# Ordering of the gated-recurrence score-map reads on VectorE against the PE key transposes that share their PSUM banks

A Trainium2 kernel in raw Bass, reviewed for correctness before it was run.

## The reference

~~~python
import jax
import jax.numpy as jnp
from jax import lax
import numpy as np
D_MODEL = 1024
BATCH = 1
SEQ = 512
DEPTH = 2
GRID_W = 64
CTX_LEN = 256
HEAD_DIM = 64
N_GROUPS = 4
GROUP_WIDTH = D_MODEL // N_GROUPS
MIX_WIDTH = N_GROUPS * GROUP_WIDTH
N_HEADS = GROUP_WIDTH // HEAD_DIM
N_KV_HEADS = N_HEADS // 2
KV_WIDTH = N_KV_HEADS * HEAD_DIM
WIN = 128
BLOCK = 128
NA_ROWS = 8
NA_COLS = 16
HGRN_CHUNK = 64
D_FF = 256 * ((8 * D_MODEL // 3 + 255) // 256)
CONV_W = 3
ROPE_BASE = 10000.0
ALPHA = (2 * DEPTH) ** 0.25
BETA = (8 * DEPTH) ** -0.25
EPS = 1e-6
IN_SPLIT = (GROUP_WIDTH, KV_WIDTH, KV_WIDTH,
            GROUP_WIDTH, KV_WIDTH, KV_WIDTH,
            GROUP_WIDTH, GROUP_WIDTH, GROUP_WIDTH, GROUP_WIDTH, GROUP_WIDTH,
            GROUP_WIDTH, GROUP_WIDTH, GROUP_WIDTH)
IN_WIDTH = sum(IN_SPLIT)
kernel_name = 'hybrid_parallel_groups_dit_block'
def _layer_norm(x, g, b):
    xf = x.astype(jnp.float32)
    mu = jnp.mean(xf, -1, keepdims=True)
    var = jnp.mean(jnp.square(xf - mu), -1, keepdims=True)
    return ((xf - mu) * lax.rsqrt(var + EPS) * g + b).astype(x.dtype)
def _rms_norm(x, g):
    xf = x.astype(jnp.float32)
    return (xf * lax.rsqrt(jnp.mean(jnp.square(xf), -1, keepdims=True) + EPS) * g).astype(x.dtype)
def _heads(a):
    return a.reshape(a.shape[0], a.shape[1], -1, HEAD_DIM)
def _split_cols(p):
    return jnp.split(p, np.cumsum(IN_SPLIT)[:-1].tolist(), axis=-1)
def _axial_rope_tables(n):
    t = jnp.arange(n)
    pos = jnp.stack([t // GRID_W, t % GRID_W], -1).astype(jnp.float32)
    n_freq = HEAD_DIM // 4
    inv = ROPE_BASE ** (-jnp.arange(n_freq, dtype=jnp.float32) / n_freq)
    ang = pos[:, :, None] * inv
    return jnp.cos(ang), jnp.sin(ang)
def _rope2d(x, cos, sin):
    B, S, H, D = x.shape
    xa = x.reshape(B, S, H, 2, 2, D // 4)
    x1, x2 = xa[..., 0, :], xa[..., 1, :]
    cs, sn = cos[:, None], sin[:, None]
    out = jnp.stack([x1 * cs - x2 * sn, x2 * cs + x1 * sn], axis=-2)
    return out.reshape(B, S, H, D).astype(x.dtype)
def _dense_attn(q, k, v, sink=None):
    B, T, H, dh = q.shape
    kvh = k.shape[2]
    g = H // kvh
    n_k = k.shape[1]
    s = jnp.einsum('btkgd,bskd->bkgts', q.reshape(B, T, kvh, g, dh), k).astype(jnp.float32) * dh ** -0.5
    if sink is not None:
        s = jnp.concatenate([s, jnp.broadcast_to(sink.astype(jnp.float32).reshape(1, kvh, g, 1, 1), (B, kvh, g, T, 1))], -1)
    p = jax.nn.softmax(s, -1)[..., :n_k].astype(v.dtype)
    return jnp.einsum('bkgts,bskd->btkgd', p, v).reshape(B, T, H * dh)
def _window_attn_latent(q, k, v, k_ctx, v_ctx, sink):
    B, S, H, dh = q.shape
    kvh = k.shape[2]
    g = H // kvh
    nb = S // BLOCK
    n_ctx = k_ctx.shape[1]
    qb = q.reshape(B, nb, BLOCK, kvh, g, dh)
    def band(a):
        ap = jnp.pad(a, ((0, 0), (WIN, WIN), (0, 0), (0, 0))).reshape(B, nb + 2, BLOCK, kvh, dh)
        return jnp.concatenate([ap[:, :-2], ap[:, 1:-1], ap[:, 2:]], axis=2)
    kb, vb = band(k), band(v)
    qpos = jnp.arange(nb)[:, None] * BLOCK + jnp.arange(BLOCK)[None]
    kpos = jnp.arange(nb)[:, None] * BLOCK - WIN + jnp.arange(3 * BLOCK)[None]
    kp = kpos[:, None, :]
    valid = (jnp.abs(qpos[:, :, None] - kp) <= WIN) & (kp >= 0) & (kp < S)
    scale = dh ** -0.5
    s_loc = jnp.einsum('bnqkgd,bnjkd->bkgnqj', qb, kb).astype(jnp.float32) * scale
    s_loc = jnp.where(valid, s_loc, -jnp.inf)
    s_ctx = jnp.einsum('bnqkgd,bckd->bkgnqc', qb, k_ctx).astype(jnp.float32) * scale
    s_sink = jnp.broadcast_to(sink.astype(jnp.float32).reshape(1, kvh, g, 1, 1, 1), (B, kvh, g, nb, BLOCK, 1))
    p = jax.nn.softmax(jnp.concatenate([s_loc, s_ctx, s_sink], -1), axis=-1).astype(v.dtype)
    n_loc = 3 * BLOCK
    o = (jnp.einsum('bkgnqj,bnjkd->bnqkgd', p[..., :n_loc], vb)
         + jnp.einsum('bkgnqc,bckd->bnqkgd', p[..., n_loc:n_loc + n_ctx], v_ctx))
    return o.reshape(B, S, H * dh)
def _global_attn_latent(q, k, v, k_ctx, v_ctx):
    B, S, H, dh = q.shape
    kvh = k.shape[2]
    g = H // kvh
    nb = S // BLOCK
    qb = q.reshape(B, nb, BLOCK, kvh, g, dh).transpose(1, 0, 2, 3, 4, 5)
    k_all = jnp.concatenate([k, k_ctx], 1)
    v_all = jnp.concatenate([v, v_ctx], 1)
    scale = dh ** -0.5
    def one_block(q_blk):
        s = jnp.einsum('bqkgd,bskd->bkgqs', q_blk, k_all).astype(jnp.float32) * scale
        p = jax.nn.softmax(s, -1).astype(v_all.dtype)
        return jnp.einsum('bkgqs,bskd->bqkgd', p, v_all)
    o = lax.map(one_block, qb)
    return o.transpose(1, 0, 2, 3, 4, 5).reshape(B, S, H * dh)
def _neigh_attn_latent(q, k, v, k_ctx, v_ctx, rpb):
    B, S, H, dh = q.shape
    rows = S // GRID_W
    kr = min(NA_ROWS, rows)
    qg = q.reshape(B, rows, GRID_W, H, dh)
    kg = k.reshape(B, rows, GRID_W, H, dh)
    vg = v.reshape(B, rows, GRID_W, H, dh)
    r = jnp.arange(rows)
    r0 = jnp.clip(r - kr // 2, 0, rows - kr)
    row_idx = r0[:, None] + jnp.arange(kr)[None]
    k_nb = kg[:, row_idx]
    v_nb = vg[:, row_idx]
    col = jnp.arange(GRID_W)
    c0 = jnp.clip(col - NA_COLS // 2, 0, GRID_W - NA_COLS)
    col_ok = (col[None] >= c0[:, None]) & (col[None] < c0[:, None] + NA_COLS)
    roff = row_idx - r[:, None] + (NA_ROWS - 1)
    coff = jnp.clip(col[None] - col[:, None], -(NA_COLS - 1), NA_COLS - 1) + (NA_COLS - 1)
    bias = rpb[:, roff[:, None, :, None], coff[None, :, None, :]]
    scale = dh ** -0.5
    s_loc = jnp.einsum('brqhd,brjchd->bhrqjc', qg, k_nb).astype(jnp.float32) * scale + bias.astype(jnp.float32)
    s_loc = jnp.where(col_ok[:, None, :], s_loc, -jnp.inf).reshape(B, H, rows, GRID_W, kr * GRID_W)
    s_ctx = jnp.einsum('brqhd,bthd->bhrqt', qg, k_ctx).astype(jnp.float32) * scale
    p = jax.nn.softmax(jnp.concatenate([s_loc, s_ctx], -1), axis=-1).astype(v.dtype)
    n_loc = kr * GRID_W
    p_loc = p[..., :n_loc].reshape(B, H, rows, GRID_W, kr, GRID_W)
    o = (jnp.einsum('bhrqjc,brjchd->brqhd', p_loc, v_nb)
         + jnp.einsum('bhrqt,bthd->brqhd', p[..., n_loc:], v_ctx))
    return o.reshape(B, S, H * dh)
def _hgrn_scan(q, k, v, logf, s0, with_output):
    B, T, H, DK = q.shape
    DV = v.shape[-1]
    L = HGRN_CHUNK
    n = T // L
    tril = jnp.tril(jnp.ones((L, L), dtype=bool))[None, :, :, None, None]
    def chunks(a):
        return a.reshape(B, n, L, H, a.shape[-1]).swapaxes(0, 1)
    def step(s, inp):
        qc, kc, vc, gc = inp
        b = jnp.cumsum(gc, axis=1)
        b_last = b[:, -1]
        s_new = jnp.exp(b_last)[..., None] * s + jnp.einsum('blhk,blhv->bhkv', kc * jnp.exp(b_last[:, None] - b), vc)
        if not with_output:
            return s_new, None
        o_inter = jnp.einsum('blhk,bhkv->blhv', qc * jnp.exp(b), s)
        diff = b[:, :, None] - b[:, None, :]
        dec = jnp.where(tril, jnp.exp(jnp.where(tril, diff, 0.0)), 0.0)
        a = jnp.sum(qc[:, :, None] * kc[:, None, :] * dec, axis=-1)
        o_intra = jnp.einsum('btsh,bshv->bthv', a, vc)
        return s_new, o_inter + o_intra
    s_fin, o = lax.scan(step, s0, (chunks(q), chunks(k), chunks(v), chunks(logf)))
    if with_output:
        o = o.swapaxes(0, 1).reshape(B, T, H, DV)
    return s_fin, o
def _hgrn_mixer(xs, cs, lb, onorm, need_ctx):
    q_x, i_x, zf_fx, zf_bx, g_x = xs
    q_c, i_c, zf_fc, zf_bc, g_c = cs
    B = q_x.shape[0]
    f32 = jnp.float32
    qh_x, ih_x = _heads(jax.nn.silu(q_x.astype(f32))), _heads(i_x.astype(f32))
    qh_c, ih_c = _heads(jax.nn.silu(q_c.astype(f32))), _heads(i_c.astype(f32))
    def gates(zf, lbd):
        f = lbd + (1.0 - lbd) * jax.nn.sigmoid(zf.astype(f32))
        return _heads(1.0 - f), _heads(jnp.log(f))
    outs_x, outs_c = [], []
    for d, (zf_x, zf_c) in enumerate(((zf_fx, zf_fc), (zf_bx, zf_bc))):
        k_x, lf_x = gates(zf_x, lb[d])
        k_c, lf_c = gates(zf_c, lb[d])
        lat = (qh_x, k_x, ih_x, lf_x)
        con = (qh_c, k_c, ih_c, lf_c)
        if d == 1:
            lat = tuple(a[:, ::-1] for a in lat)
            con = tuple(a[:, ::-1] for a in con)
        s0 = jnp.zeros((B, N_HEADS, HEAD_DIM, HEAD_DIM), f32)
        s_ctx, o_ctx = _hgrn_scan(*con, s0, need_ctx)
        _, o_lat = _hgrn_scan(*lat, s_ctx, True)
        if d == 1:
            o_lat = o_lat[:, ::-1]
            if need_ctx:
                o_ctx = o_ctx[:, ::-1]
        outs_x.append(o_lat)
        outs_c.append(o_ctx)
    def readout(o, gate):
        y = _rms_norm(o, onorm.reshape(N_HEADS, HEAD_DIM).astype(f32))
        y = y.reshape(o.shape[0], o.shape[1], GROUP_WIDTH) * jax.nn.silu(gate.astype(f32))
        return y.astype(gate.dtype)
    out_x = readout(outs_x[0] + outs_x[1], g_x)
    out_c = readout(outs_c[0] + outs_c[1], g_c) if need_ctx else None
    return out_x, out_c
def _token_mixers(px, pc, cos, sin, sink, qk_gain, lb, onorm, rpb, need_ctx):
    (qa, ka, va, qb, kb, vb, qc, ic, fcf, fcb, gc, qd, kd, vd) = _split_cols(px)
    (qa_c, ka_c, va_c, qb_c, kb_c, vb_c, qc_c, ic_c, fcf_c, fcb_c, gc_c, qd_c, kd_c, vd_c) = _split_cols(pc)
    ka_c, va_c = _heads(ka_c), _heads(va_c)
    o_a = _window_attn_latent(_rope2d(_heads(qa), cos, sin), _rope2d(_heads(ka), cos, sin), _heads(va), ka_c, va_c, sink)
    nq = lambda a: _rms_norm(_heads(a), qk_gain[0])
    nk = lambda a: _rms_norm(_heads(a), qk_gain[1])
    kb_c, vb_c = nk(kb_c), _heads(vb_c)
    o_b = _global_attn_latent(_rope2d(nq(qb), cos, sin), _rope2d(nk(kb), cos, sin), _heads(vb), kb_c, vb_c)
    o_c, oc_ctx = _hgrn_mixer((qc, ic, fcf, fcb, gc), (qc_c, ic_c, fcf_c, fcb_c, gc_c), lb, onorm, need_ctx)
    kd_c, vd_c = _heads(kd_c), _heads(vd_c)
    o_d = _neigh_attn_latent(_heads(qd), _heads(kd), _heads(vd), kd_c, vd_c, rpb)
    mix_x = jnp.concatenate([o_a, o_b, o_c, o_d], -1)
    mix_c = None
    if need_ctx:
        mix_c = jnp.concatenate([
            _dense_attn(_heads(qa_c), ka_c, va_c, sink),
            _dense_attn(nq(qb_c), kb_c, vb_c),
            oc_ctx,
            _dense_attn(_heads(qd_c), kd_c, vd_c)], -1)
    return mix_x, mix_c
def _conv_ffn(h, w_up, conv_w, conv_b, w_down):
    u = h @ w_up
    up = jnp.pad(u, ((0, 0), (1, 1), (0, 0)))
    u = up[:, :-2] * conv_w[0] + up[:, 1:-1] * conv_w[1] + up[:, 2:] * conv_w[2] + conv_b
    a, v = jnp.split(u, 2, axis=-1)
    return (jax.nn.silu(a) * v) @ w_down
def setup_inputs(seed: int = 0) -> dict:
    key = jax.random.key(seed)
    ks = jax.random.split(key, 19)
    f32 = jnp.float32
    nrm = lambda k, shape, s: jax.random.normal(k, shape, f32) * s
    return {
        'x': nrm(ks[0], (BATCH, SEQ, D_MODEL), 1.0),
        'c': nrm(ks[1], (BATCH, D_MODEL), 1.0),
        'ctx': nrm(ks[2], (BATCH, CTX_LEN, D_MODEL), 1.0),
        'c_ctx': nrm(ks[3], (D_MODEL,), 1.0),
        'w_mod': nrm(ks[4], (DEPTH, D_MODEL, 6 * D_MODEL), 0.5 * D_MODEL ** -0.5),
        'b_mod': nrm(ks[5], (DEPTH, 6 * D_MODEL), 0.02),
        'w_in': nrm(ks[6], (DEPTH, D_MODEL, IN_WIDTH), D_MODEL ** -0.5),
        'w_out': nrm(ks[7], (DEPTH, MIX_WIDTH, D_MODEL), BETA * MIX_WIDTH ** -0.5),
        'ln_g': 1.0 + nrm(ks[8], (DEPTH, 2, D_MODEL), 0.02),
        'ln_b': nrm(ks[9], (DEPTH, 2, D_MODEL), 0.02),
        'attn_sink': nrm(ks[10], (DEPTH, N_HEADS), 1.0),
        'qk_norm': 1.0 + nrm(ks[11], (DEPTH, 2, HEAD_DIM), 0.02),
        'hgrn_lb_logits': nrm(ks[12], (2, DEPTH, GROUP_WIDTH), 1.0),
        'hgrn_onorm': 1.0 + nrm(ks[13], (DEPTH, GROUP_WIDTH), 0.02),
        'na_rpb': nrm(ks[14], (DEPTH, N_HEADS, 2 * NA_ROWS - 1, 2 * NA_COLS - 1), 0.1),
        'ffn_w_up': nrm(ks[15], (DEPTH, D_MODEL, 2 * D_FF), D_MODEL ** -0.5),
        'ffn_conv_w': nrm(ks[16], (DEPTH, CONV_W, 2 * D_FF), CONV_W ** -0.5),
        'ffn_conv_b': nrm(ks[17], (DEPTH, 2 * D_FF), 0.02),
        'ffn_w_down': nrm(ks[18], (DEPTH, D_FF, D_MODEL), BETA * D_FF ** -0.5),
    }
def reference(x, c, ctx, c_ctx, w_mod, b_mod, w_in, w_out, ln_g, ln_b, attn_sink, qk_norm,
              hgrn_lb_logits, hgrn_onorm, na_rpb, ffn_w_up, ffn_conv_w, ffn_conv_b, ffn_w_down):
    cos, sin = _axial_rope_tables(x.shape[1])
    p_lb = jax.nn.softmax(hgrn_lb_logits.astype(jnp.float32), axis=1)
    lb_all = jnp.cumsum(p_lb, axis=1) - p_lb[:, :1]
    s_c = jax.nn.silu(c)
    s_cc = jax.nn.silu(c_ctx)
    h_x, h_c = x, ctx
    for l in range(DEPTH):
        need_ctx = l < DEPTH - 1
        mod_x = (s_c @ w_mod[l] + b_mod[l])[:, None, :]
        mod_c = s_cc @ w_mod[l] + b_mod[l]
        sa_x, ca_x, ga_x, sf_x, cf_x, gf_x = jnp.split(mod_x, 6, axis=-1)
        sa_c, ca_c, ga_c, sf_c, cf_c, gf_c = jnp.split(mod_c, 6, axis=-1)
        px = (h_x * (1.0 + ca_x) + sa_x) @ w_in[l]
        pc = (h_c * (1.0 + ca_c) + sa_c) @ w_in[l]
        mix_x, mix_c = _token_mixers(px, pc, cos, sin, attn_sink[l], qk_norm[l], lb_all[:, l],
                                     hgrn_onorm[l], na_rpb[l], need_ctx)
        h_x = _layer_norm(ALPHA * h_x + ga_x * (mix_x @ w_out[l]), ln_g[l, 0], ln_b[l, 0])
        f_x = _conv_ffn(h_x * (1.0 + cf_x) + sf_x, ffn_w_up[l], ffn_conv_w[l], ffn_conv_b[l], ffn_w_down[l])
        h_x = _layer_norm(ALPHA * h_x + gf_x * f_x, ln_g[l, 1], ln_b[l, 1])
        if need_ctx:
            h_c = _layer_norm(ALPHA * h_c + ga_c * (mix_c @ w_out[l]), ln_g[l, 0], ln_b[l, 0])
            f_c = _conv_ffn(h_c * (1.0 + cf_c) + sf_c, ffn_w_up[l], ffn_conv_w[l], ffn_conv_b[l], ffn_w_down[l])
            h_c = _layer_norm(ALPHA * h_c + gf_c * f_c, ln_g[l, 1], ln_b[l, 1])
    return h_x
_drawn_inputs = setup_inputs
def setup_inputs(seed=0):
    import zlib
    import numpy as np
    out = dict(_drawn_inputs(seed))
    spreads = {}
    factors = {'ctx': 6.257,
     'c_ctx': 2.754,
     'b_mod': 5.721,
     'attn_sink': 64.0,
     'qk_norm': 8.0,
     'hgrn_lb_logits': 8.0,
     'hgrn_onorm': 47.695,
     'na_rpb': 64.0,
     'ffn_conv_b': 8.0}
    for name, (base, spread) in spreads.items():
        noise = np.random.default_rng([zlib.crc32(name.encode()), seed]).standard_normal(out[name].shape)
        drawn = base * np.exp(spread * noise) if base else spread * noise
        out[name] = jnp.asarray(drawn.astype(out[name].dtype))
    for name, factor in factors.items():
        out[name] = (out[name] * factor).astype(out[name].dtype)
    return out
~~~

## The kernel before

This version failed with a data race:

~~~text
PsumBankConflict: PSUM bank conflict (core 0): DVE READ(PS1) and the earlier PE WRITE(PS1) both use PSUM bank 2, partitions 0-31, and nothing orders them: the earlier instruction is PE instruction #1235 and engine DVE is only synchronized with PE instructions through #1234. Two engines may not access one 2048-byte PSUM bank within the same 32-partition quadrant at the same time, reads included and whether or not their bytes overlap (here partitions 0-127 on PE and 0-127 on DVE): the bank is one single-ported RAM per partition and the hardware does not arbitrate. On trn2 the NEFF runs to completion and NRT reports TRAINIUM_NC_ERROR_TYPE_PSUM_COLLISION (NRT_EXEC_COMPLETED_WITH_ERR, code 1004), a colliding read can return corrupted data and a colliding Activation or DVE write is mostly dropped; measured for every pairing of a PE write, an Activation read or write and a DVE read or write in one block, clean across quadrants and across banks. Order the two with a semaphore wait, or put them on different banks. (neuron-cc's scheduler fences such pairs, in a pass concourse does not run; Tile serializes the accesses to each PSUM bank.)
Prior Instruction I-1840 :  PE Matmult out=[dt.float32@PS1_set+448:[[1024, 128], [1, 64]]] in=[dt.float32@CN_set:[[1024, 64], [1, 64]], dt.float32@W_set+5248:[[9984, 64], [1, 128]]] start_tensor_calc=True stop_tensor_calc=True is_transpose=True tile_size=(64, 128) tile_position=(0, 0) 
[cut]
~~~

Parts that the change does not touch are left out, as marked.

~~~python
import concourse.bass as bass
from concourse import mybir
from contextlib import ExitStack
import math
D_MODEL, SEQ, CTX, DEPTH = 1024, 512, 256, 2
P = 128
KT = D_MODEL // P
TOK = SEQ + CTX
NLT, NCT = SEQ // P, CTX // P
NT = NLT + NCT
HEADS, HD = 4, 64
D_FF = 256 * ((8 * D_MODEL // 3 + 255) // 256)
FT = D_FF // P
ALPHA = (2 * DEPTH) ** 0.25
EPS = 1e-6
SCALE = HD ** -0.5
NEG = -1e30
LEVELS = 7
GRID_W, NA_ROWS, NA_COLS = 64, 8, 16
BIAS_ROWS = 2 * NA_ROWS - 2
SLOT = 2048
RING = 3
ACT_LEVELS = 2
COARSE = 2
KDN = 4
DN_GROUPS = -(-FT // KDN)
QA, KVA, QB, KVB, QC, IC, FCF, FCB, GC, QD, KD, VD = range(12)
FEATURE = (QC, FCF, FCB, QD, KD)
LATENT_ONLY = (QA, QB, QC, GC, QD)
MOD_FIRST = 8
EARLY = 5
# ... lines 32 to 38 left out
ORDERS = ((QC, GC, IC, QB, KVB, FCF, FCB, QA, KVA, VD, QD, KD),
          (QC, GC, IC, FCF, FCB, QA, KVA, QB, KVB, VD, QD, KD))
PIECES = 4
UNITS = 4 * NT
# ... lines 43 to 110 left out
USES = uses()
STREAM = list(dict.fromkeys(USES))
SLOT_AT = {key: n for n, key in enumerate(STREAM)}
# ... lines 114 to 127 left out
PLAN = ring_plan()
ENTRY = 2 * TOK + 2 * 512
def hybrid_backbone(nc, weights, x, ctx_in, consts, masks, params, bias_d, ln_rows, kept, out):
    f32, u8 = mybir.dt.float32, mybir.dt.uint8
    f32r = mybir.dt.float32r
    ALU, ACT, AX = mybir.AluOpType, mybir.ActivationFunctionType, mybir.AxisListType.X
    stack = ExitStack()
    starts = {}
    def sb(name, cols, dt=f32):
        starts[name] = -(-nc.sbuf_base // 32) * 32
        return stack.enter_context(nc.sbuf_tensor(name, [P, cols], dt))
    def sem(name):
        return stack.enter_context(nc.semaphore(name))
    with stack:
        H = sb("H", NT * D_MODEL)
        X = sb("X", KT * TOK)
        U = sb("U", 21504)
        W = sb("W", 9984)
        WR = sb("WR", RING * SLOT)
        CN = sb("CN", 1024)
        MK = sb("MK", 2 * LEVELS * 64, u8)
        PR = sb("PR", 1312)
        MOD = sb("MOD", DEPTH * 96)
        SC = sb("SC", 104)
        ST = sb("ST", 4 * 32 + 64 + 64)
        PS = [stack.enter_context(nc.psum_tensor(f"PS{i}", [P, 1024], f32)) for i in range(4)]
        XH = nc.alloc_sbuf_tensor_at("XH", [P, KT * TOK], f32r, offset=starts["X"])
        XL = nc.alloc_sbuf_tensor_at("XL", [P, KT * TOK], f32r, offset=starts["U"] + 4 * FT * TOK)
        EU = nc.alloc_sbuf_tensor_at("EU", [P, 21504], f32r, offset=starts["U"])
        EV = nc.alloc_sbuf_tensor_at("EV", [P, 2 * TOK], f32r, offset=starts["W"] + 4 * 1536)
        EW = nc.alloc_sbuf_tensor_at("EW", [P, 2 * ENTRY], f32r, offset=starts["W"] + 4 * 6656)
        WS = nc.alloc_sbuf_tensor_at("WS", [P, 2 * SLOT], f32r, offset=starts["W"] + 4 * 7680)
        HL = nc.alloc_sbuf_tensor_at("HL", [P, NT * D_MODEL], f32r, offset=starts["H"])
        WL = nc.alloc_sbuf_tensor_at("WL", [P, RING * SLOT], f32r, offset=starts["WR"])
# ... lines 162 to 235 left out
        EX = [W[:, i * 1152:(i + 1) * 1152].rearrange("p (e t) -> p e t", e=9) for i in range(2)]
        QE = [W[:, 2304 + i * 1024:2304 + (i + 1) * 1024] for i in range(2)]
        QL = [q[:, P:].rearrange("p (m t) -> p m t", m=LEVELS) for q in QE]
        KE = [W[:, 4352 + i * 1024:4352 + (i + 1) * 1024].rearrange("p (e t) -> p e t", e=8) for i in range(2)]
        YB = [W[:, 6400 + i * 256:6400 + (i + 1) * 256] for i in range(2)]
        QK = [W[:, 6912 + i * 128:6912 + (i + 1) * 128] for i in range(4)]
        KB = [W[:, 7424 + i * 128:7424 + (i + 1) * 128] for i in range(4)]
        CB = [W[:, 7936 + i * 128:7936 + (i + 1) * 128] for i in range(2)]
        AT = [[W[:, 8192 + (2 * d + i) * 256:8192 + (2 * d + i + 1) * 256].rearrange("p (h t) -> p h t", h=2)
               for i in range(2)] for d in range(2)]
        SS = W[:, 9216:9728].rearrange("p (d b v) -> p d b v", d=2, b=2)
        KDT = [W[:, 9728 + i * 128:9728 + (i + 1) * 128] for i in range(2)]
        osq = W[:, 6656:8192]
        PB = [W[:, i * 1536:(i + 1) * 1536] for i in range(2)]
        PT = [W[:, 3072 + i * 1536:3072 + (i + 1) * 1536] for i in range(2)]
        RB = [W[:, 6144 + i * 256:6144 + (i + 1) * 256] for i in range(2)]
# ... lines 252 to 261 left out
        DEC = ST[:, 216:220]
# ... lines 263 to 325 left out
        maps = sem("maps")
        kdt = sem("kdt")
        kd_in = sem("kd_in")
        fine = sem("fine")
# ... lines 330 to 423 left out
        for l in range(DEPTH):
            for d in range(2):
                order = [NLT + c for c in range(NCT)][::1 - 2 * d] + list(range(NLT))[::1 - 2 * d]
                for step, t in enumerate(order):
                    for b in range(2):
# ... lines 429 to 431 left out
                        u.out = t < NLT or has_ctx(l)
                        u.state = step < NT - 1
                        u.no, u.ns = n_out, n_st
                        n_out += u.out
                        n_st += u.state
                        units.append(u)
        units_of = [[u for u in units if u.l == l] for l in range(DEPTH)]
# ... lines 439 to 472 left out
        SCAN_OUT = 11
# ... lines 474 to 590 left out
        POOL_K = 3
# ... lines 592 to 605 left out
        def unit_end(l):
            us = [u for u in units if u.l <= l]
            return len(us), sum(u.out for u in us), sum(u.state for u in us)
        def mods_done(l):
            return 24 * (l + 1) + (EARLY if has_ctx(l) else 0)
# ... lines 611 to 645 left out
        def _(pe):
# ... lines 647 to 798 left out
            def hgrn(l):
# ... lines 800 to 815 left out
                def turn_keys(u):
                    for hh in range(2):
                        rows = slice(64 * hh, 64 * hh + 64)
                        mm = pe.transpose(turned(u, hh), KE[u.g % 2][rows, 7, :], ident[rows, rows])
                    mm.then_inc(kdt, 1)
                def outputs(u):
                    vslice = ci[:, u.t, u.b * P:(u.b + 1) * P]
                    if u.ns >= 1:
                        pe.wait_ge(s_new, u.ns)
                    if u.no >= 1:
                        pe.wait_ge(o_out, u.no)
                    if u.out:
                        ob = bank(6)
                        pe.wait_ge(atd, u.no + 1)
                        if u.step >= 1:
                            prev = [w for w in us if w.d == u.d and w.b == u.b and w.step == u.step - 1][0]
                            pe.wait_ge(s_new, prev.ns + 1)
                        pe.matmul(ob[:, P:P + 2], QK[u.g % 4], sel, start=True, stop=True)
                        for hh in range(2):
# ... lines 835 to 839 left out
                        mm.then_inc(o_sum, 1)
                    if u.state:
                        pe.wait_ge(kd_in, u.ns + 1)
                        pe.matmul(bank(6)[:, 256:256 + P], KDT[u.ns % 2], vslice, start=True, stop=True).then_inc(kv_sum, 1)
                for i in range(len(us) + 1):
                    if i < len(us):
                        u = us[i]
                        pe.wait_ge(ke, u.g + 1)
                        if i >= 2:
                            if us[i - 2].out:
                                pe.wait_ge(atd, us[i - 2].no + 1)
                            if us[i - 2].state:
                                pe.wait_ge(kd_in, us[i - 2].ns + 1)
                        if u.out:
                            score_maps(u)
                        if u.state:
                            turn_keys(u)
                    if i >= 1:
# ... lines 858 to 1038 left out
        def _(act):
# ... lines 1040 to 1139 left out
            def hgrn(l):
                us = units_of[l]
                act.preload_act_table_set("natural_log_exp_and_others")
                for i in range(-3, len(us)):
# ... lines 1144 to 1148 left out
                    if 0 <= i + 2 < len(us):
# ... lines 1150 to 1154 left out
                        if u.g >= 2 and units[u.g - 2].out:
                            act.wait_ge(qe, units[u.g - 2].no + 1)
                        if u.ns >= 4:
                            act.wait_ge(s_new, u.ns - 3)
                        E, cb = EX[u.g % 2], CB[u.g % 2]
                        if u.out:
# ... lines 1161 to 1173 left out
                    if i >= 0:
                        u = us[i]
                        if u.out:
                            act.wait_ge(fine, u.no + 1)
                        if u.state:
                            act.wait_ge(kdt, u.ns + 1)
                            if u.ns >= 2:
                                act.wait_ge(kv_sum, u.ns - 1)
                            both = PS[1 + u.g % 2].rearrange("p (h c) -> p h c", h=2)[:, :, LEVELS * 64:LEVELS * 64 + 64]
                            act.activation(KDT[u.ns % 2].rearrange("p (h c) -> p h c", h=2), both, ACT.Copy).then_inc(kd_in, 1)
                        if u.out:
                            maps4 = PS[1 + u.g % 2].rearrange("p (h m c) -> p h m c", h=2, c=64)
# ... lines 1186 to 1326 left out
        def _(dve):
# ... lines 1328 to 1430 left out
                                              ALU.add).then_inc(pc_val, 1)
                    if m > 0:
                        low_acts(l, 0)
                    low_acts(l, 1)
                    return
                for k in range(KT + 1):
                    if k < KT:
                        dve.wait_ge(tp_lat, KT * m + k + 1)
                        if k >= 2:
                            dve.wait_ge(x_low, KT * l + k - 1)
                        dve.tensor_scalar(xv[:, k % 2, :], lat_bank(m, k), scale(k, 0), shift(k, 0), ALU.mult,
                                          ALU.add).then_inc(x_val, 1)
                    if with_ctx and k >= 1:
                        dve.wait_ge(tp_ctx, ctx_before[m] + k)
                        if k >= 3:
                            dve.wait_ge(xc_low, k - 2)
                        dve.tensor_scalar(xvc[:, (k - 1) % 2, :], ctx_bank(m, k - 1), scale(k - 1, 1), shift(k - 1, 1),
                                          ALU.mult, ALU.add).then_inc(xc_val, 1)
            def fold_norm(m):
                l, j0, _ = stages[m + 1]
                dve.wait_ge(mod_done, mods_done(l))
                g, b = [lncol[:, m, w, :].unsqueeze(2).broadcast_to([P, KT, 2]) for w in range(2)]
                scale, shift = mod3[:, l, j0 + 8:j0 + 16, :], mod3[:, l, j0:j0 + 8, :]
                step(dve.tensor_tensor(ftmp, scale, b, ALU.mult))
                step(dve.tensor_tensor(shift, shift, ftmp, ALU.add))
                dve.tensor_tensor(scale, scale, g, ALU.mult).then_inc(folded, 1)
            def square_heads(j):
                if j.slot not in (QB, KVB):
                    return
                heads = 4 if j.slot == QB else 2
                dve.wait_ge(job_act, j.after[0])
                if j.r >= 1:
                    dve.wait_ge(roped, j.r)
                src4 = raw_of(j).rearrange("p (i h d) -> p i h d", i=2, d=HD)[:, :, 0:heads, :]
                rb3 = [w.rearrange("p (h d) -> p h d", d=HD)[:, 0:heads, :] for w in rb]
                for i in range(2):
                    ins = dve.tensor_tensor(rb3[i], src4[:, i], src4[:, i], ALU.mult)
                    mark(ins) if i == 0 else step(ins)
                for i in range(2):
                    ins = dve.tensor_reduce(rss[:, 4 * i:4 * i + heads], rb3[i], AX, ALU.add)
                    mark(ins) if i == 0 else step(ins)
                r8 = rss[:, 0:8]
                if heads == 2:
                    for i in range(2):
                        ins = dve.tensor_scalar(rss[:, 4 * i:4 * i + 2], rss[:, 4 * i:4 * i + 2], 1.0 / HD, EPS,
                                                ALU.mult, ALU.add)
                else:
                    ins = dve.tensor_scalar(r8, r8, 1.0 / HD, EPS, ALU.mult, ALU.add)
                ins.then_inc(ss_ready, 1)
            def rotate(j):
                l, heads = j.l, 4 if j.slot in (QA, QB) else 2
                rw = raw_of(j)
                ro = rot[j.r % 2]
                dve.wait_ge(job_act, j.after[0])
                if j.r >= 1:
                    dve.wait_ge(roped, j.r)
                if j.r >= 2:
                    dve.wait_ge(rot_tp, j.r - 1)
                src4 = rw.rearrange("p (i h d) -> p i h d", i=2, d=HD)[:, :, 0:heads, :]
                rb3 = [w.rearrange("p (h d) -> p h d", d=HD)[:, 0:heads, :] for w in rb]
                if j.slot in (QB, KVB):
                    rs[0] += 1
                    dve.wait_ge(root_ready, rs[0])
                    for i in range(2):
                        ins = dve.tensor_tensor(rb3[i], src4[:, i],
                                                rss[:, 8 + 4 * i:8 + 4 * i + heads].unsqueeze(2).broadcast_to([P, heads, HD]),
                                                ALU.mult)
                        mark(ins) if i == 0 else step(ins)
                    gain = qkn[:, l, 0 if j.slot == QB else 1, :].unsqueeze(1).broadcast_to([P, heads, HD])
                    plain = j.a * 2 >= NLT
                    dst = ro.rearrange("p (i h d) -> p i h d", i=2, d=HD)[:, :, 0:heads, :] if plain else src4
                    for i in range(2):
                        ins = dve.tensor_tensor(dst[:, i], rb3[i], gain, ALU.mult)
                        if plain and i == 1:
                            ins.then_inc(roped, 1)
                        elif i == 0:
                            mark(ins)
                        else:
                            step(ins)
                    if plain:
                        return
                elif j.a * 2 >= NLT:
                    dve.tensor_copy(ro, rw).then_inc(roped, 1)
                    return
                for i in range(2):
                    t = 2 * j.a + i
                    s = rw[:, i * 256:i * 256 + heads * HD]
                    o = ro[:, i * 256:i * 256 + heads * HD]
                    b_ = rb[i][:, 0:heads * HD]
                    mark(dve.tensor_tensor(o.rearrange("p (h d) -> p h d", d=HD), s.rearrange("p (h d) -> p h d", d=HD),
                                           cosv[:, t, :].unsqueeze(1).broadcast_to([P, heads, HD]), ALU.mult))
                    s5 = s.rearrange("p (h a f d) -> p h a f d", a=2, f=2, d=HD // 4)
                    b5 = b_.rearrange("p (h a f d) -> p h a f d", a=2, f=2, d=HD // 4)
                    t5 = sinv[:, t, :].rearrange("p (a f d) -> p a f d", a=2, f=2)
                    for f in range(2):
                        ins = dve.tensor_tensor(b5[:, :, :, f, :], s5[:, :, :, 1 - f, :],
                                                t5[:, :, f, :].unsqueeze(1).broadcast_to([P, heads, 2, HD // 4]), ALU.mult)
                        mark(ins)
                dve.wait_ge(dve_step, steps[0])
                for i in range(2):
                    o = ro[:, i * 256:i * 256 + heads * HD]
                    ins = dve.tensor_tensor(o, o, rb[i][:, 0:heads * HD], ALU.add)
                ins.then_inc(roped, 1)
            def project(l):
                pending = []
                for j in own_of[l]:
                    if j.kind == "mod":
                        continue
                    for n in j.mods:
                        dve.wait_ge(mod_sum, n + 1)
                        mod_out(n // 24, n % 24, mod_bank(n)[:, 256:260])
                    if j.is_e:
                        forget(j)
                    if pending:
                        rotate(pending.pop())
                    if j.rope:
                        square_heads(j)
                        pending.append(j)
                    if j.slot == GC:
                        dve.wait_ge(job_act, j.after[0])
                        for i in range(2):
                            g = cg[:, 2 * j.a + i, :]
                            dve.tensor_tensor(g, g, onorm[:, l, :], ALU.mult)
                assert not pending
            def forget(j):
                lo, hi = (0, SEQ) if j.b == 0 else (SEQ, TOK)
                d = 0 if j.slot == FCF else 1
                z = cz[d][:, j.a, lo:hi]
                e = 2 * d + j.a
                dve.wait_ge(job_act, j.after[0])
                step(dve.tensor_scalar(z, z, 1.0, None, ALU.add))
                step(dve.reciprocal(z, z))
                dve.tensor_scalar(z, z, oml4[:, j.l, e:e + 1], lb4[:, j.l, e:e + 1], ALU.mult,
                                  ALU.add).then_inc(e_in, 1)
            def hgrn(l):
                us = units_of[l]
                dve.memset(W[:, 8192:9728], 0.0).then_inc(zeroed, 1)
                dve.wait_ge(zeroed, l + 2)
                waiting = []
                for i in range(-2, len(us) + 1):
                    if 0 <= i + 2 < len(us):
                        u = us[i + 2]
                        E, cb, ln = EX[u.g % 2], CB[u.g % 2], YB[u.g % 2]
                        dve.wait_ge(lnr, u.g + 1)
                        if u.g >= 2:
                            dve.wait_ge(expd, u.g - 1)
                            dve.wait_ge(ke, u.g - 1)
                            dve.wait_ge(subs, u.g)
                            if units[u.g - 2].out:
                                dve.wait_ge(qe, units[u.g - 2].no + 1)
                        r = slice(None, None, 1 - 2 * u.d)
                        scan = dve.tensor_tensor_scan(cb[:, r], ln[:, 0:P][:, r], ln[:, P:2 * P][:, r], 0.0,
                                                      ALU.add, ALU.add)
                        if not u.out:
                            scan.then_inc(subs, 1)
                        else:
                            step(scan)
                            for m in range(ACT_LEVELS, LEVELS):
                                half = P >> (m + 1)
                                ref = half - 1 + u.d
                                c3 = cb.rearrange("p (n w) -> p n w", w=2 * half)
                                ins = dve.tensor_tensor(E[:, 1 + m, :].rearrange("p (n w) -> p n w", w=2 * half), c3,
                                                        c3[:, :, ref:ref + 1].broadcast_to([P, P // (2 * half), 2 * half]),
                                                        ALU.subtract)
                            ins.then_inc(subs, 1)
                    nxt = us[i + 1] if 0 <= i + 1 < len(us) and us[i + 1].out else None
                    cur = us[i] if 0 <= i < len(us) and us[i].out else None
                    if nxt:
                        u = nxt
                        dve.wait_ge(expd, u.g + 1)
                        if u.no >= 2:
                            dve.wait_ge(o_sum, u.no - 1)
                        dve.tensor_tensor(QE[u.g % 2].rearrange("p (e t) -> p e t", e=8), EX[u.g % 2][:, 0:8, :],
                                          cq[:, u.b, u.t * P:(u.t + 1) * P].unsqueeze(1).broadcast_to([P, 8, P]),
                                          ALU.mult).then_inc(qe, 1)
                    if cur:
                        u = cur
                        if u.no >= 2:
                            dve.wait_ge(o_sum, u.no - 1)
                        dve.wait_ge(maps, u.no + 1)
                        maps4 = PS[1 + u.g % 2].rearrange("p (h m c) -> p h m c", h=2, c=64)
                    for m in range(LEVELS):
                        w = P >> (m + 1)
                        if i >= 1 and m >= 2:
                            u = us[i - 1]
                            if u.out and m == 2:
                                dve.wait_ge(o_sum, u.no + 1)
                                if u.state:
                                    dve.wait_ge(kv_sum, u.ns + 1)
                                if u.no:
                                    dve.wait_ge(o_out, u.no)
                                if u.d == 1:
                                    mark(dve.tensor_tensor(cz[0][:, u.b, u.t * P:(u.t + 1) * P], bank(6)[:, 0:P],
                                                           cz[0][:, u.b, u.t * P:(u.t + 1) * P], ALU.add))
                                    if not cur:
                                        dve.wait_ge(dve_step, steps[0])
                            elif u.out and m in (3, 4):
                                hh = m - 3
                                o = cz[0][:, u.b, u.t * P + 64 * hh:u.t * P + 64 * hh + 64]
                                base = o if u.d else bank(6)[:, 64 * hh:64 * hh + 64]
                                ins = dve.scalar_tensor_tensor(o, ci[:, u.t, u.b * P + 64 * hh:u.b * P + 64 * hh + 64],
                                                               bank(6)[:, P + hh:P + hh + 1], base, ALU.mult, ALU.add)
                                if hh == 1:
                                    ins.then_inc(o_out, 1)
                            elif u.state and m >= 5:
                                hh = m - 5
                                if hh == 0:
                                    dve.wait_ge(kv_sum, u.ns + 1)
                                    if u.ns >= 1:
                                        dve.wait_ge(s_new, u.ns)
                                rows, cols = slice(64 * hh, 64 * hh + 64), slice(64 * hh, 64 * hh + 64)
                                s = SS[rows, u.d, u.b, cols]
                                ins = dve.scalar_tensor_tensor(s, s, DEC[rows, u.g % 4:u.g % 4 + 1], bank(6)[rows, 256 + 64 * hh:320 + 64 * hh],
                                                               ALU.mult, ALU.add)
                                if hh == 1:
                                    ins.then_inc(s_new, 1)
                        if cur and m >= COARSE:
                            u = cur
                            if m > COARSE:
                                dve.wait_ge(dve_step, steps[0])
                            dst = AT[u.d][u.no % 2].rearrange("p h (n f t) -> p h n f t", f=2, t=w)[:, :, :, 1 - u.d, :]
                            src = maps4[:, :, m, :].rearrange("p h (n t) -> p h n t", t=w)
                            msk = mk4[:, u.d, m, :].rearrange("p (n t) -> p n t", t=w).unsqueeze(1)
                            ins = dve.copy_predicated(dst, msk.broadcast_to([P, 2, 64 // w, w]), src)
                            if m < LEVELS - 1:
                                mark(ins)
                            else:
                                ins.then_inc(fine, 1)
                    for j in waiting:
                        rotate(j)
                    waiting = []
                    for j in beside.get((l, i - 1), []):
                        if j.rope:
                            if waiting:
                                rotate(waiting.pop())
                            square_heads(j)
                            waiting.append(j)
                        if j.is_e:
                            forget(j)
                assert not waiting
            def scan_out(l, part):
                nt = tiles(l)
                n = 2 * nt
                sq = [osq[:, b * 768:b * 768 + n * HD] for b in range(2)]
                o = [cz[0][:, b, 0:nt * P] for b in range(2)]
                if part < 2:
                    dve.wait_ge(o_out, unit_end(l)[1])
                    dve.tensor_tensor(sq[part], o[part], o[part], ALU.mult).then_inc(sq_done, 1)
                elif part < 4:
                    b = part - 2
                    dve.wait_ge(sq_done, 2 * l + b + 1)
                    ins = dve.tensor_reduce(ross[:, b * n:(b + 1) * n], sq[b].rearrange("p (n d) -> p n d", d=HD), AX, ALU.add)
                    ins.then_inc(ro_sq, 1)
                elif part < 6:
                    b = part - 4
                    dve.wait_ge(ro_rstd, l + 1)
                    ob3 = o[b].rearrange("p (n d) -> p n d", d=HD)
                    rr = ross[:, b * n:(b + 1) * n].unsqueeze(2).broadcast_to([P, n, HD])
                    dve.tensor_tensor(ob3, ob3, rr, ALU.mult).then_inc(ro_scaled, 1)
                elif part < 8:
                    b = part - 6
                    dve.wait_ge(ro_scaled, 2 * l + b + 1)
                    obt = o[b].rearrange("p (t c) -> p t c", c=P)
                    dve.tensor_tensor(obt, obt, cg[:, 0:nt, b * P:(b + 1) * P], ALU.mult).then_inc(ro_out, 1)
            def attention(l):
                au = atts_of[l]
                zeros = lambda n: zcol.broadcast_to([P, n])
                def finish(a):
                    s4 = stat[:, a.quad % 4]
                    dve.wait_ge(ex, 2 * a.r + 2)
                    if a.grp == "A":
                        dve.wait_ge(snk_ex, a.sinks)
                        step(dve.tensor_tensor(s4[:, 4, :], s4[:, 4, :], s4[:, 6, :], ALU.add))
                    dve.reciprocal(s4[:, 7, :], s4[:, 4, :]).then_inc(den_ready, 1)
                def outputs(a):
                    k0 = {"A": 0, "B": 2, "D": 6}[a.grp]
                    dve.wait_ge(pt_act, a.root_chunk.done[0])
                    dve.wait_ge(o_pv, a.r + 1)
                    roots = RB[a.quad % 2].rearrange("p (k t) -> p k t", k=2)
                    dve.tensor_tensor(x3[:, k0:k0 + 2, a.t * P:(a.t + 1) * P],
                                      bank(7)[:, 0:256].rearrange("p (k t) -> p k t", k=2), roots,
                                      ALU.mult).then_inc(o_norm, 1)
                def scores(a):
                    s4 = stat[:, a.quad % 4]
                    cols = a.nk * P
                    pb = [PB[a.r % 2][:, hh * cols:(hh + 1) * cols] for hh in range(2)]
                    part = [s4[:, 0, 2 * a.p + hh:2 * a.p + hh + 1] for hh in range(2)]
                    negm = [s4[:, 3, 2 * a.p + hh:2 * a.p + hh + 1] for hh in range(2)]
                    init = [nsink[:, l, a.p + 2 * hh:a.p + 2 * hh + 1] if a.grp == "A" else -8 * NEG for hh in range(2)]
                    if a.r - au[0].r >= 2:
                        dve.wait_ge(p_tp, au[a.r - au[0].r - 2].last_chunk.index + 1)
                    if a.nl == 0 or a.grp == "B":
                        dve.wait_ge(sc_sum, a.s_ctx)
                        for hh in range(2):
                            ins = dve.tensor_tensor_reduce(pb[hh], PS[hh][:, 512 - a.nl:512 + CTX], zeros(cols), -SCALE,
                                                           init[hh], ALU.add, ALU.min, negm[hh])
                            ins.then_inc(mx, 1)
                        return
                    dve.wait_ge(sc_sum, a.s_loc)
                    for hh in range(2):
                        if a.grp == "A":
                            at0 = P * (1 - (a.t - a.lo))
                            add = amask[:, at0:at0 + a.nl]
                        else:
                            e0 = 64 * (6 - 2 * a.t)
                            add = biasv[:, 2 * a.p + hh, e0:e0 + a.nl]
                        dve.tensor_tensor_reduce(pb[hh][:, 0:a.nl], PS[hh][:, 512 - a.nl:512], add, -SCALE, init[hh],
                                                 ALU.add, ALU.min, part[hh]).then_inc(loc_read, 1)
                    for hh in range(2):
                        dve.wait_ge(loc_read, a.n_loc - 1 + hh)
                        if hh == 0:
                            dve.wait_ge(sc_sum, a.s_ctx)
                        dve.tensor_tensor_reduce(pb[hh][:, a.nl:], PS[hh][:, 512:512 + CTX], zeros(CTX), -SCALE,
                                                 part[hh], ALU.add, ALU.min, negm[hh]).then_inc(mx, 1)
                for i in range(len(au) + 3):
                    if 0 <= i - 3 < len(au) and au[i - 3].p == 1:
                        outputs(au[i - 3])
                    if i < len(au):
                        a = au[i]
                        if a.grp == "D":
                            dve.wait_ge(bias_ready, l + 1)
                        scores(a)
                        if a.grp == "A" and a.p == 1:
                            s4 = stat[:, a.quad % 4]
                            dve.wait_ge(mx, 2 * a.r + 2)
                            heads = sinkv[:, l, :].rearrange("p (h q) -> p q h", h=2)
                            dve.tensor_tensor(s4[:, 5, :].rearrange("p (q h) -> p q h", h=2), heads,
                                              s4[:, 3, :].rearrange("p (q h) -> p q h", h=2), ALU.add).then_inc(snk, 1)
                    for c in chunks_at.get((l, i), []):
                        if c.eng == "dve":
                            dve.wait_ge(p_tp, c.index + 1)
                            if c.a.r - au[0].r >= 2:
                                dve.wait_ge(o_pv, c.a.r - 1)
                            dve.tensor_copy(PT[c.a.r % 2][:, c.lo * P:c.hi * P],
                                            bank(4 + c.n % 3)[:, 0:(c.hi - c.lo) * P]).then_inc(pt_dve, 1)
                    if 0 <= i - 1 < len(au) and au[i - 1].p == 1:
                        finish(au[i - 1])
                    if i >= 1:
                        scan_out(l, i - 1)
            def residual(m):
                l, i = res[m]
                nt, tb = tiles(l), tiles_before[m]
                def normalise(t):
                    b = bnb[:, t, :]
                    dve.wait_ge(rstd_ready, tb + t + 1)
                    lnp = lnp_of(m)
                    step(dve.scalar_tensor_tensor(h3[:, t, :], h3[:, t, :], b[:, 12:13], lnp[:, 0:1024], ALU.subtract,
                                                  ALU.mult))
                    dve.scalar_tensor_tensor(h3[:, t, :], h3[:, t, :], b[:, 14:15], lnp[:, 1024:2048], ALU.mult,
                                             ALU.add).then_inc(ln_done, 1)
                def low_parts(qs):
                    for q in qs:
                        dve.wait_ge(tile_high, 2 * q.q + 1)
                        high, low = split_parts(q, nt)[0]
                        dve.tensor_tensor(low, (x3, g3)[i][:, q.k, 0:nt * P], high, ALU.subtract).then_inc(acts_low, 1)
                ahead = len(k_tiles[m]) // 2 + 4
                for n in range(2):
                    low_parts(k_tiles[m][:ahead] if n == 0 else k_tiles[m][ahead:])
                    for t in range(nt):
                        job = n * nt + t
                        if job == 0:
# ... lines 1792 to 1858 left out
        def _(pool):
# ... lines 1860 to 1876 left out
            def hgrn(l):
# ... lines 1878 to 1888 left out
                for i in range(-3, len(us)):
# ... lines 1890 to 1902 left out
                    if 0 <= i + 1 < len(us):
# ... lines 1904 to 1906 left out
                        if u.g >= 2:
                            w = units[u.g - 2]
                            if w.out:
                                pool.wait_ge(maps, w.no + 1)
                            if w.state:
                                pool.wait_ge(kdt, w.ns + 1)
                        if u.g >= 4 and units[u.g - 4].out:
                            pool.wait_ge(o_sum, units[u.g - 4].no + 1)
# ... lines 1915 to 2043 left out
def kernel(x, c, ctx, c_ctx, w_mod, b_mod, w_in, w_out, ln_g, ln_b, attn_sink, qk_norm, hgrn_lb_logits,
# ... lines 2045 to 2048 left out
    A = np.asarray
# ... lines 2050 to 2088 left out
    aps = [nc.dram_tensor(f"in_{k}", v.shape, mybir.dt.from_np(v.dtype), kind="ExternalInput").ap()
           for k, v in arrays.items()]
    out = nc.dram_tensor("out_h", (SEQ, D_MODEL), mybir.dt.float32, kind="ExternalOutput").ap()
    kept = nc.dram_tensor("kept", (SEQ, D_MODEL), mybir.dt.float32, kind="Internal").ap()
# ... lines 2093 to 2096 left out
~~~

## The change

In the HGRN phase, PE writes seven levels of score maps for a unit into `PS[1 + u.g % 2]`, then transposes the decayed keys into the last 64 columns of each of the same two banks. VectorE evacuates the fine levels into `AT`; ScalarE afterwards copies the keys into `KDT` and takes the coarse levels. The change makes VectorE wait for the unit's key transposes (`kdt`) as well as its score maps (`maps`) before it reads those banks, so PE is finished with both banks when VectorE starts.

~~~diff
--- before.py
+++ after.py
@@ -1607,8 +1607,10 @@
                         u = cur
                         if u.no >= 2:
                             dve.wait_ge(o_sum, u.no - 1)
                         dve.wait_ge(maps, u.no + 1)
+                        if u.state:
+                            dve.wait_ge(kdt, u.ns + 1)
                         maps4 = PS[1 + u.g % 2].rearrange("p (h m c) -> p h m c", h=2, c=64)
                     for m in range(LEVELS):
                         w = P >> (m + 1)
                         if i >= 1 and m >= 2:
~~~

## The check

The check is the build for the chip, then a run in the instruction-level simulator with its race detector on. The run must end, and the outputs must be finite and agree with the reference within bounds. The ways it can end:

A. it passes
B. a data race: two accesses to the same memory (SBUF, PSUM or DRAM) that nothing orders, a PSUM bank conflict among them
C. a semaphore race: a wait that different increments can meet, or an increment or clear that is not ordered with a wait and can change what the wait sees
D. deadlock or hang: instructions wait on each other for ever, whether the build finds the cycle, the simulator stops, or the run times out
E. NaN or inf turns up in an output or on the way
F. wrong values: finite, but they differ from the reference by more than the check allows
G. a read of memory that was never written or still holds another tile's data, or an access out of bounds
H. the build refuses the kernel: no space, an operand or instruction that the hardware rules do not allow, or a check of the builder such as low-precision accumulation
I. the chip stops the program with an error

## The review, before the run

**The reported conflict.** Each half of `PS[1 + g % 2]` is one 2 KiB bank. Columns 0..447 hold the maps and 448..511 the turned keys. PE issues `score_maps(u)` and then `turn_keys(u)`, and `maps` covers only the first. The new `dve.wait_ge(kdt, u.ns + 1)` names the increment on the second transpose, so both transposes are covered. Units without state issue no transposes and correctly skip the wait. Closed.

**Counts.** `kdt` rises once per state unit, on PE only. `u.ns` counts state units before this one, across layers. ScalarE, Pool and now VectorE all wait for `ns + 1` in the same sense. No semaphore race.

**Deadlock.** Nothing in `turn_keys` waits, and it directly follows `score_maps` in the PE queue. At trip i PE needs `atd` and `kd_in` of unit i-2, both from ScalarE's trip i-2, and `outputs(us[i-2])` needs `o_out` of unit i-3 from VectorE's trip i-2. No cycle is added.

**Reuse of the map banks.** PE at unit i waits `atd` and/or `kd_in` of unit i-2. ScalarE reads only after `fine`, so VectorE's reads are ordered through ScalarE. A context unit of layer 1 has no maps, and `kd_in` alone suffices. Its first transposes follow `ke`, which appears to come after the earlier VectorE and ScalarE reads.

**KDT.** Two buffers are indexed by `ns % 2`. ScalarE waits `kv_sum >= ns - 1` before overwriting and PE waits `kd_in >= ns + 1` before reading. Safe.

**KE slot 7.** Pool waits `kdt` of unit g-2 before reuse. Safe.

**Bank 6.** PE waits `s_new >= ns` and `o_out >= no`. VectorE waits `o_sum` and, for state units, `kv_sum` before its first read. Safe.

**DEC.** At g = 12 the `s_new >= 7` wait alone does not cover unit 8. ScalarE's earlier `fine` wait for unit 9 does, because unit 8's state updates are issued before that increment.

**Least trusted: the backward-direction output sum on VectorE.** For `u.d == 1` at m == 2, `mark(dve.tensor_tensor(cz[0]...))` writes 128 columns of `cz[0]`. At m == 3 the `scalar_tensor_tensor` with `base = o` reads the first 64 of them. An explicit wait follows the first write only under `if not cur`.

When `cur` exists, the m == 2 block should supply the wait, but its guard is `if m > COARSE` with `COARSE = 2`, which is false at m == 2. One `copy_predicated` is issued, and the m == 3 read comes before that trip's `dve_step` wait. So the sequence is write, one unrelated op, read, with no semaphore between. The columns for hh = 1 are covered by the wait later in m == 3; those for hh = 0 are not.

With `COARSE` at 0 or 1 the wait would fall in the right place. The case first arises around i = 13 in layer 0 (`us[12].d == 1`, `us[13]` out). The earlier run stopped at a unit using the first map buffer, probably the first unit, and may never have reached it.

The VectorE page of the Trainium skill says that program order does not make a same-engine read-after-write safe, though it also reports that one intervening op removed the staleness on silicon. The rest of this kernel relies on semaphores even with ops in between: `loc_read` with one intervening reduction, `s_new` across units, `sq_done` and `ro_scaled`. That suggests the detector wants a semaphore. The doubt is whether this stretch already passed in an older version.

**Shapes and numerics.** The change adds only a wait. Values, dtypes and allocation are untouched, and the earlier version built.

Chances: A 0.37, B 0.54, C 0.01, D 0.02, E 0.01, F 0.03, G 0.01, H 0.005, I 0.005.

Forecast: B.

## The result

The version failed with a data race.

~~~text
RaceCondition: Single-core race (core 0)
READ(U) without proper synchronization with prior op WRITE(U) which is DVE instruction #463, but this READ is only synchronized with DVE instructions through #456.
Prior Instruction I-17907 : DVE TensorTensor wait:S[o_out]>=12 out=[dt.float32@U_set+5248:[[21504, 128], [1, 128]]] in=[dt.float32@PS3_set:[[1024, 128], [1, 128]], dt.float32@U_set+5248:[[21504, 128], [1, 128]]] op=AluOpType.add  update:S[dve_step]++1
Current Instruction I-17909 : DVE TensorScalarPtr out=[dt.float32@U_set+5248:[[21504, 128], [1, 64]]] in=[dt.float32@U_set+2816:[[21504, 128], [1, 64]], dt.float32@PS3_set+128:[[1024, 128], [1, 1]], dt.float32@U_set+5248:[[21504, 128], [1, 64]]] op0=AluOpType.mult reverse0=False op1=AluOpType.add reverse1=False apply_transpose=False is_tensor_scalar_addr=False is_scalar_tensor_tensor=True is_tensor_tensor_scan=False negate_second_output=False 
~~~

## The repair

A later version passed the same check. Against the failing version:

~~~diff
--- before.py
+++ after.py
@@ -1618,22 +1618,23 @@
                             if u.out and m == 2:
                                 dve.wait_ge(o_sum, u.no + 1)
                                 if u.state:
                                     dve.wait_ge(kv_sum, u.ns + 1)
                                 if u.no:
                                     dve.wait_ge(o_out, u.no)
                                 if u.d == 1:
                                     mark(dve.tensor_tensor(cz[0][:, u.b, u.t * P:(u.t + 1) * P], bank(6)[:, 0:P],
                                                            cz[0][:, u.b, u.t * P:(u.t + 1) * P], ALU.add))
-                                    if not cur:
-                                        dve.wait_ge(dve_step, steps[0])
+                                    added = steps[0]
                             elif u.out and m in (3, 4):
                                 hh = m - 3
+                                if u.d == 1:
+                                    dve.wait_ge(dve_step, added)
                                 o = cz[0][:, u.b, u.t * P + 64 * hh:u.t * P + 64 * hh + 64]
                                 base = o if u.d else bank(6)[:, 64 * hh:64 * hh + 64]
                                 ins = dve.scalar_tensor_tensor(o, ci[:, u.t, u.b * P + 64 * hh:u.b * P + 64 * hh + 64],
                                                                bank(6)[:, P + hh:P + hh + 1], base, ALU.mult, ALU.add)
                                 if hh == 1:
                                     ins.then_inc(o_out, 1)
                             elif u.state and m >= 5:
                                 hh = m - 5
                                 if hh == 0:
~~~

## Why

**The fault.** It lies in the part of VectorE's `hgrn` loop that adds the backward direction's output to the forward one. At m == 2, for `u.d == 1`, `mark(dve.tensor_tensor(cz[0]...` writes 128 columns of `cz[0]` and raises `dve_step`. At m == 3, `base = o if u.d else ...` makes the `scalar_tensor_tensor` read the first 64 of those columns. Nothing on VectorE waits for the add in between.

Two guards together leave the gap:

- `if not cur:` places the explicit wait only where the trip has no current output unit.
- With a current unit, the only other candidate at m == 2 is the wait under `if m > COARSE:`. With `COARSE = 2` it is false at m == 2. At m == 3 it is true, but that code stands after the read.

**Which trip.** The add carries `wait:S[o_out]>=12`, which comes from `dve.wait_ge(o_out, u.no)`, so `u.no` is 12. One direction of layer 0 has 6 tiles times 2 blocks, 12 units. All of them have outputs if layer 0 keeps its context, as the reference requires. So this is `us[12]`, the first backward unit, handled as `us[i - 1]` at i = 13. There `cur` is `us[13]`, so the wait under `if not cur:` is not emitted.

The operands agree. Both instructions name `U_set+5248`, 128 columns written and 64 read, and `PS3_set+128` is `bank(6)[:, P + hh:...]` with hh = 0.

**The numbers #456 and #463.** At i = 13 VectorE issues the scan for `us[15]` through `step(scan)`, then five subtractions (m = 2 to 6), the `QE` product and the add. If #456 is the scan, which `step` waits for, the add is 456 + 5 + 1 + 1 = 463. That fits the message, though the body of `step` is not printed. By the code, the only engine operation between add and read is the m == 2 `copy_predicated`. I-17908, the id between the two, is not itself printed.

**The change under review.** The added `kdt` wait does not cause this race, whose lines are the same in both versions. The earlier run stopped at a PSUM bank conflict. This one ran on to a different error, and the repair leaves the `kdt` wait in place.

**The repair.** `added = steps[0]` records the `dve_step` count that includes the add. `if u.d == 1: dve.wait_ge(dve_step, added)`, at m == 3 and m == 4, puts the wait directly before each read, whether or not `cur` exists. That count takes in the add and not the `copy_predicated` marked after it.

This is a real ordering of write before read, so it cures the fault as the checker defines it. The wait at m == 4 names a count already reached at m == 3 and adds nothing. The removed `if not cur:` wait is made redundant by the new one. The repair touches nothing else, and the later version passed.

**Not settled.** No run shows whether the unordered read returned stale values.

## On a chip

Harm on a chip is not shown. The Trainium skill's VectorE page reports stale same-engine reads on trn2 for two consecutive operations without a semaphore, but says that one intervening operation removed the staleness in its measurements, and by the code one `copy_predicated` stands between these two. The page gives that as a measurement and adds that AWS's compiler treats such a read as needing a semaphore, so the code relied on timing; this kernel on a chip was not run.

## The review in hindsight

The review was right in letter and place. The deciding step was to set the two guards against the real constant: "its guard is `if m > COARSE` with `COARSE = 2`, which is false at m == 2". It then saw that the m == 3 wait comes after the read. It named `us[12]` at i = 13 and separated the hh = 0 columns, which were uncovered, from the hh = 1 columns, which the later wait at m == 3 covers. The tool reported exactly the hh = 0 read.

It also closed the suspicions about the new `kdt` wait itself, and nothing in the run contradicts that.

Its remaining doubt was whether this stretch had passed in an older version. Its remark that the earlier run stopped "probably" at the first unit was a guess; only its remark that the earlier run may never have reached this stretch leaned on it.

## What to carry to other kernels

When one branch omits a wait because another branch is expected to supply it, put the actual constants into both guards and check that the wait is issued before the read, not merely in the same loop body. Treat a write and a later read on the same VectorE queue as needing a semaphore; this checker rejected such a read with one other operation in between. After a repair lets a run go further, review the code it newly reaches, such as the first unit of the second direction, and not only the changed lines.
